# A change to a kernel

A Trainium2 kernel in Tile. Each change is traced through the code before it is run; then its result is given, and at the end why.

## The inputs

From the reference program:

~~~python
D_MODEL = 1024
BATCH = 1
SEQ = 2048
DEPTH = 1
DEC_BATCH = 1
DEC_SEQ = 64
PAST_LEN = 256
CHUNK = 64
Q_BLOCK = 128
MLA_HEADS = 8
MLA_NOPE = 64
MLA_ROPE = 32
MLA_QK = MLA_NOPE + MLA_ROPE
MLA_V = 64
MLA_Q_RANK = 384
MLA_KV_RANK = 256
ROPE_THETA = 10000.0
GLA_HEADS = 4
GLA_DK = 64
GLA_DV = 128
GLA_GATE_RANK = 16
GLA_TAU = 16.0
MIX_WIDTH = MLA_HEADS * MLA_V + GLA_HEADS * GLA_DV
FFN_DIM = 2816
CONV_W = 3
EPS = 1e-6
COL_SIZES = (MLA_Q_RANK, MLA_KV_RANK, MLA_ROPE, GLA_HEADS * GLA_DK, GLA_HEADS * GLA_DK,
             GLA_HEADS * GLA_DV, GLA_GATE_RANK, GLA_HEADS * GLA_DV)
IN_COLS = (MLA_Q_RANK + MLA_KV_RANK + MLA_ROPE + 2 * GLA_HEADS * GLA_DK
           + GLA_HEADS * GLA_DV + GLA_GATE_RANK + GLA_HEADS * GLA_DV)
kernel_name = 'hybrid_mla_gla_convffn_stream_step'
_drawn_inputs = setup_inputs
def setup_inputs(seed: int = 0) -> dict:
    key = jax.random.key(seed)
    ks = list(jax.random.split(key, 32))
    def nrm(i, shape, s=1.0):
        return jax.random.normal(ks[i], shape, jnp.float32) * s
    def gain(i, n):
        return 1.0 + nrm(i, (DEPTH, n), 0.02)
    return {
        'x_prompt': nrm(0, (BATCH, SEQ, D_MODEL)),
        'x_sample': nrm(1, (DEC_BATCH, DEC_SEQ, D_MODEL)),
        'c_prompt': nrm(2, (BATCH, D_MODEL)),
        'c_sample': nrm(3, (DEC_BATCH, D_MODEL)),
        'cache_ckv': nrm(4, (DEPTH, DEC_BATCH, PAST_LEN, MLA_KV_RANK)),
        'cache_kpe': nrm(5, (DEPTH, DEC_BATCH, PAST_LEN, MLA_ROPE)),
        'state_gla': nrm(6, (DEPTH, DEC_BATCH, GLA_HEADS, GLA_DK, GLA_DV)),
        'state_ffn_conv': nrm(7, (DEPTH, DEC_BATCH, CONV_W - 1, FFN_DIM)),
        'w_ada': nrm(8, (DEPTH, D_MODEL, 6 * D_MODEL), 0.5 * D_MODEL ** -0.5),
        'b_ada': nrm(9, (DEPTH, 6 * D_MODEL), 0.02),
        'g_norm1': gain(10, D_MODEL),
        'w_in': nrm(11, (DEPTH, D_MODEL, IN_COLS), D_MODEL ** -0.5),
        'g_qa': gain(12, MLA_Q_RANK),
        'w_uq': nrm(13, (DEPTH, MLA_Q_RANK, MLA_HEADS * MLA_QK), MLA_Q_RANK ** -0.5),
        'g_qn': gain(14, MLA_QK),
        'g_kva': gain(15, MLA_KV_RANK),
        'w_ukv': nrm(16, (DEPTH, MLA_KV_RANK, MLA_HEADS * (MLA_NOPE + MLA_V)), MLA_KV_RANK ** -0.5),
        'g_kn': gain(17, MLA_QK),
        'w_a2': nrm(18, (DEPTH, GLA_GATE_RANK, GLA_HEADS * GLA_DK), GLA_GATE_RANK ** -0.5),
        'b_a2': nrm(19, (DEPTH, GLA_HEADS * GLA_DK), 0.1),
        'g_gla': gain(20, GLA_DV),
        'w_out': nrm(21, (DEPTH, MIX_WIDTH, D_MODEL), MIX_WIDTH ** -0.5),
        'g_norm2': gain(22, D_MODEL),
        'w_up': nrm(23, (DEPTH, D_MODEL, 2 * FFN_DIM), D_MODEL ** -0.5),
        'w_conv': nrm(24, (DEPTH, CONV_W, FFN_DIM), CONV_W ** -0.5),
        'b_conv': nrm(25, (DEPTH, FFN_DIM), 0.02),
        'w_down': nrm(26, (DEPTH, FFN_DIM, D_MODEL), FFN_DIM ** -0.5),
    }
def setup_inputs(seed=0):
    import zlib
    import numpy as np
    out = dict(_drawn_inputs(seed))
    spreads = {}
    factors = {'cache_ckv': 3.493,
     'cache_kpe': 6.719,
     'g_qa': 8.0,
     'w_uq': 3.264,
     'g_qn': 8.0,
     'g_kva': 3.025,
     'g_kn': 8.0,
     'g_gla': 8.0,
     'g_norm2': 2.818,
     'b_conv': 8.0}
    for name, (base, spread) in spreads.items():
        noise = np.random.default_rng([zlib.crc32(name.encode()), seed]).standard_normal(out[name].shape)
        drawn = base * np.exp(spread * noise) if base else spread * noise
        out[name] = __import__('jax').numpy.asarray(drawn.astype(out[name].dtype))
    for name, factor in factors.items():
        out[name] = (out[name] * factor).astype(out[name].dtype)
    return out
~~~

## The kernel

This version passes the check below. Parts that the changes do not touch are left out, as marked.

~~~python
from contextlib import ExitStack
import numpy as np
import concourse.bacc as _bacc
import concourse.bass as bass
import concourse.tile as tile
from concourse import mybir
from concourse._compat import with_exitstack
from concourse.bass_utils import run_bass_kernel_spmd as _run
F32 = mybir.dt.float32
F32R = mybir.dt.float32r
BF16 = mybir.dt.bfloat16
U8 = mybir.dt.uint8
# ... lines 13 to 17 left out
P = 128
D = 1024
KD = D // P
SEQ = 2048
SMP = 64
PAST = 256
NT = SEQ // P
TOK = SEQ + SMP
KEYS = SEQ + PAST + SMP
# ... lines 27 to 29 left out
ROPE = 32
QK = NOPE + ROPE
QR = 384
KVR = 256
GH = 4
GDK = 64
GDV = 128
GR = 16
FF = 2816
NF = FF // P
EPS = 1e-6
SCALE = QK ** -0.5
C_KV = QR
C_GQ = QR + KVR + ROPE
C_GV = C_GQ + 512
C_LR = C_GV + 512
IN_COLS = C_LR + GR + 512
LEVELS = (64, 32, 16, 8, 4, 2, 1)
AHEAD = 2
# ... lines 49 to 55 stand in the diff
    tc: tile.TileContext,
    x_prompt, x_sample, c_prompt, c_sample, cache_ckv, cache_kpe, state_gla, state_ffn_conv,
    w_ada, b_ada, g_norm1, w_in, g_qa, w_uq, g_qn, g_kva, w_ukv, g_kn, w_a2, b_a2, g_gla,
    w_out, g_norm2, w_up, w_conv, b_conv, w_down,
    c_ident, c_fold, c_rope, c_sums, c_masks, c_hide,
    y_prompt, y_sample, ckv_prompt, kpe_prompt, gla_prompt, conv_prompt,
    ckv_sample, kpe_sample, gla_sample, conv_sample,
):
    nc = tc.nc
    V, S, G, T, Q = nc.vector, nc.scalar, nc.gpsimd, nc.tensor, nc.sync
    cst = ctx.enter_context(tc.tile_pool(name="cst", bufs=1))
    dr = ctx.enter_context(tc.tile_pool(name="dr", bufs=1, space=DRAM))
    ps = ctx.enter_context(tc.tile_pool(name="ps", bufs=8, space=PSUM))
    sm = ctx.enter_context(tc.tile_pool(name="sm", bufs=4))
    def bank():
        return ps.tile([P, 512], F32, tag="bank", name="bank")
    def const(shape, name, dt=F32):
        return cst.tile(shape, dt, tag=name, name=name)
    def split(hi, lo, src, hi_eng="act", lo_eng=None):
        if hi_eng == "act":
            S.copy(hi, src)
        else:
            V.tensor_copy(hi, src)
        (lo_eng or V).tensor_tensor(lo, src, hi.bitcast(F32), op=ALU.subtract)
    def mm3(out, lhs, rhs, first, last):
        pairs = ((lhs[0], rhs[0]), (lhs[0], rhs[1]), (lhs[1], rhs[0]))
        for i, (a, b) in enumerate(pairs):
            T.matmul(out, a, b, start=first and i == 0, stop=last and i == 2)
    def rsqrt(dst, src, scale, bias, n, w):
        m = sm.tile([P, w], F32, tag=f"ms{w}", name="ms")
        V.tensor_scalar(m[:n], src, scale, bias, op0=ALU.mult, op1=ALU.add)
        G.tensor_tensor(dst, m[:n], mhalf[:n, :w], op=ALU.pow)
    ident = const([P, P], "ident")
    Q.dma_start(ident, c_ident)
    mhalf = const([P, 8], "mhalf")
    G.memset(mhalf, -0.5)
    hT_d = [dr.tile([P, KD, P if t < NT else SMP], F32, tag=f"hTd{t}", name=f"hT_d{t}") for t in range(NT + 1)]
    qT_d = dr.tile([HM, QK, TOK], F32, tag="qTd", name="qT_d")
    kT_d = dr.tile([HM, QK, KEYS], F32, tag="kTd", name="kT_d")
    v_d = dr.tile([HM, P, NKT, 64], F32, tag="vd", name="v_d")
    mix_d = [dr.tile([512 if g < 4 else SMP, D], F32, tag=f"mixd{g}", name=f"mix_d{g}") for g in range(5)]
    x1_d = dr.tile([TOK, D], F32, tag="x1d", name="x1_d")
    comb_d = [dr.tile([P, 8, 4, 64], F32, tag=f"combd{t}", name=f"comb_d{t}") for t in range(4, NT)]
# ... lines 99 to 105 stand in the diff
        n, c0 = ((16, 0), (21, 16))[i]
        pt = bank()
        T.transpose(pt[:, :n], rows[i], ident[:n, :n])
        V.tensor_copy(cols[:, c0:c0 + n], pt[:, :n])
# ... lines 110 to 115 stand in the diff
    with tc.issue_after(silu.ins):
        S.preload_act_table_set("natural_log_exp_and_others")
    ones2 = const([P, 2, 2], "ones2", F32R)
    onesf = const([P, 2, 2], "onesf")
    V.memset(onesf, 0.0)
    for s in range(2):
        V.memset(onesf[:, s, s:s + 1], 1.0)
    V.tensor_copy(ones2, onesf)
    gqk_col = const([QK, 1], "gqk_col")
    fold = const([P, 64], "fold")
    def gains(pool):
        rows.append(pool.tile([21, P], F32, tag="rows1", name="rows1", bufs=1))
        V.memset(rows[1], 0.0)
        Q.dma_start(rows[1][0:8], as_rows(g_norm1))
        Q.dma_start(rows[1][8:16], as_rows(g_norm2))
        Q.dma_start(rows[1][16:19], as_rows(g_qa))
        Q.dma_start(rows[1][19:20, :NOPE], g_qn[:, :NOPE])
        Q.dma_start(rows[1][20:21, :NOPE], g_kn[:, :NOPE])
        Q.dma_start(fold, c_fold)
# ... lines 135 to 137 left out
        V.scalar_tensor_tensor(gqk_col[:NOPE], cols[:NOPE, 35:36], SCALE, cols[:NOPE, 36:37],
                               op0=ALU.mult, op1=ALU.mult)
        yield
    mod_a = [const([P, KD, 2], f"mod_a{i}") for i in range(2)]
    mod_b = [const([P, KD, 2], f"mod_b{i}") for i in range(2)]
    def ada_bias(pool, ci):
        bb = pool.tile([2, 512], F32, tag="ada_b", name="ada_b", bufs=2)
        Q.dma_start(bb, b_ada[:, ci * 512:(ci + 1) * 512].partition_broadcast(2))
# ... lines 146 to 150 left out
    def ada_rows(pool, ci, po, bb):
        mod, half = divmod(ci, 2)
        row = pool.tile([2, 512], F32, tag="ada_r", name="ada_r", bufs=2)
        V.tensor_tensor(row, po[:2, :], bb, op=ALU.add)
        if mod in (2, 5):
            Q.dma_start(gate_d[mod // 3, :, half * 512:(half + 1) * 512], row)
# ... lines 157 to 159 left out
        pc = bank()
        for j in range(4):
            T.transpose(pc[:, 2 * j:2 * j + 2], row[:, j * P:(j + 1) * P], ident[:2, :2])
        src = pc[:, :8].rearrange("p (j s) -> p j s", s=2)
        ks = slice(half * 4, half * 4 + 4)
        if is_scale:
            gcol = cols[:, 16 + 8 * i + half * 4:16 + 8 * i + half * 4 + 4]
            for s in range(2):
                V.scalar_tensor_tensor(mod_a[i][:, ks, s], src[:, :, s], 1.0, gcol, op0=ALU.add, op1=ALU.mult)
        else:
            V.tensor_copy(mod_b[i][:, ks, :], src)
    def ada_first(pool, mod):
        bbs = [ada_bias(pool, 2 * mod + i) for i in range(2)]
        ws = []
        for k in range(KD):
            w = stage(pool)
            Q.dma_start(w, w_ada[k * P:(k + 1) * P, mod * D:(mod + 1) * D])
            ws.append(w)
        yield
        po = [bank(), bank()]
        for k in range(KD):
            for i in range(2):
                T.matmul(po[i][:2, :], cs[:, k, :], ws[k][:, i * 512:(i + 1) * 512], start=k == 0, stop=k == KD - 1)
        yield
        gens_ = [ada_rows(pool, 2 * mod + i, po[i], bbs[i]) for i in range(2)]
# ... lines 185 to 187 left out
        run(*gens_)
    def stage(pool):
        return pool.tile([P, D], F32, tag="wst", name="wst", bufs=10)
    def ada_later(pool, cis):
        for ci in cis:
            bb = ada_bias(pool, ci)
            acc_ = [pool.tile([P, 512], F32, tag=f"ada_acc{s}", name=f"ada_acc{s}") for s in range(2)]
            for k in range(KD):
                w = ada_w(pool, ci, k, 4)
                for s in range(2):
                    if k == 0:
                        V.tensor_scalar(acc_[s], w, cs[:, k, s:s + 1], None, op0=ALU.mult)
                    else:
                        V.scalar_tensor_tensor(acc_[s], w, cs[:, k, s:s + 1], acc_[s], op0=ALU.mult, op1=ALU.add)
# ... lines 202 to 204 left out
            po = bank()
            for s in range(2):
                parts = [pool.tile([P, 512], F32R, tag="wst", name=f"ada_p{i}", bufs=4) for i in range(2)]
                split(*parts, acc_[s], lo_eng=G)
                for i in range(2):
                    T.matmul(po[:2, :], ones2[:, s, :], parts[i], start=s + i == 0, stop=s + i == 2)
            yield from ada_rows(pool, ci, po, bb)
            yield
    def run(*gens):
        for g in gens:
            for _ in g:
                pass
    def norm_rows(pool, x, n, bufs=1):
        junk = pool.tile([P, D], BF16, tag="junk", name="junk", bufs=1)
        ss = sm.tile([P, 1], F32, tag="ss", name="ss")
        S.activation(junk[:n], x[:n], AF.Square, accum_out=ss[:n])
        r = sm.tile([P, 1], F32, tag="r", name="r")
        rsqrt(r[:n], ss[:n], 1.0 / D, EPS, n, 1)
        xn = pool.tile([P, D], F32, tag="xn", name="xn", bufs=bufs)
        V.tensor_scalar(xn[:n], x[:n], r[:n], None, op0=ALU.mult)
        return xn
    def modulate_T(xn, n, i, seq, hT):
        for half in range(2):
            pt = bank()
            for j in range(4):
                k = half * 4 + j
                T.transpose(pt[:, j * n:(j + 1) * n], xn[:n, k * P:(k + 1) * P], ident[:n, :n])
            for j in range(4):
                k = half * 4 + j
                a, b = mod_a[i][:, k, seq:seq + 1], mod_b[i][:, k, seq:seq + 1]
                if j % 2:
                    S.activation(hT[:, k, :n], pt[:, j * n:(j + 1) * n], AF.Identity, scale=a, bias=b)
                else:
                    V.tensor_scalar(hT[:, k, :n], pt[:, j * n:(j + 1) * n], a, b, op0=ALU.mult, op1=ALU.add)
    c_g = ctx.enter_context(ExitStack())
    G_COLS = ((1024, 272), (0, 512), (512, 512), (1296, 256))
    w_g = {}
    def alloc_wg(pool, c, ks):
        w = G_COLS[c][1]
        for i in range(2):
            t_ = pool.tile([P, len(ks), w], F32R, tag=f"w_g{c}_{ks[0]}_{i}", name=f"w_g{c}_{ks[0]}_{i}")
            for j, k in enumerate(ks):
                w_g[c, k, i] = t_[:, j]
    def load_wg(pool, c, k, bufs):
        c0, w = G_COLS[c]
        s = pool.tile([P, 512], F32, tag="wst", name="wst", bufs=bufs)
        Q.dma_start(s[:, :w], w_in[k * P:(k + 1) * P, C_GQ + c0:C_GQ + c0 + w])
        split(w_g[c, k, 0], w_g[c, k, 1], s[:, :w])
    b_ = {}
    wh = None
    def gla_tile(t, n, seq, src, pos0, tok0):
        hT = wh.tile([P, KD, P], F32, tag="hT", name="hT")
        Q.dma_start(hT[:, :, :n], hT_d[t])
        hs = [wh.tile([P, KD, P], F32R, tag=f"hs{i}", name=f"hs{i}", bufs=2) for i in range(2)]
        split(hs[0][:, :, :n], hs[1][:, :, :n], hT[:, :, :n])
        yield "load"
        pr = {}
        def proj(c, k0, k1):
            c0, w = G_COLS[c]
            if k0 == 0:
                pr[c] = bank()
            for k in range(k0, k1):
                mm3(pr[c][:n, :w], [hs[i][:, k, :n] for i in range(2)],
                    [w_g[c, k, i] for i in range(2)], k == 0, k == KD - 1)
# ... lines 269 to 273 left out
        og = b_.get("wk", wh).tile([P, 512], F32, tag="og", name="og")
# ... lines 275 to 282 left out
        wk = b_["wk"]
        pt = bank()
# ... lines 285 to 315 left out
        pt = bank()
# ... lines 317 to 323 left out
        a_sb = b_["att"][2 if seq else t % 2]
# ... lines 325 to 355 left out
        gate = sg.rearrange("p (h e) -> p h e", e=GDV)
# ... lines 357 to 379 left out
        po = [bank(), bank()]
# ... lines 381 to 422 left out
        for dst, src, w in ((sums, c_sums, 3), (masks, c_masks, 4)):
# ... lines 424 to 429 left out
    with ExitStack() as c1:
        w1 = c1.enter_context(tc.tile_pool(name="w1", bufs=1))
        st = c1.enter_context(tc.tile_pool(name="st1", bufs=2))
        wk = c1.enter_context(tc.tile_pool(name="wk1", bufs=1))
        c_u = c1.enter_context(ExitStack())
        wu = c_u.enter_context(tc.tile_pool(name="wu", bufs=1))
# ... lines 436 to 450 left out
        def heads_T(src, n, dst_dram, tok0, scale):
            o = wk.tile([QK, HM, P], F32, tag="headT", name="headT", bufs=1)
            for half in range(2):
                pt = bank()
# ... lines 455 to 466 left out
        def keys(ckv, kpe, n, tab, kt):
# ... lines 468 to 475 left out
            pt = bank()
# ... lines 477 to 481 left out
            po = [bank(), bank()]
# ... lines 483 to 511 left out
        def mla_tile(t, n, seq, src, pos0, tok0):
# ... lines 513 to 552 left out
            pt = bank()
# ... lines 554 to 592 left out
        with tc.tile_pool(name="st0", bufs=2, side="right") as st0:
# ... lines 594 to 644 left out
        for t in range(len(tiles) + 2):
            at = lambda i: gens[i] if 0 <= i < len(tiles) else iter(())
# ... lines 647 to 679 left out
    def after_projections():
        nonlocal wr
        wr = c_r.enter_context(tc.tile_pool(name="wr", bufs=2, side="right"))
        for i in range(2):
            kk0.append(wr.tile([QK + 4, KEYS], F32R, tag=f"kk0_{i}", name=f"kk0_{i}", bufs=1))
            qq0.append(wr.tile([QK + 4, 512], F32R, tag=f"qq0_{i}", name=f"qq0_{i}", bufs=1))
        hide = []
        for i in range(2):
            hide.append(wr.tile([QK + 4, 512], F32, tag="qkst", name="hide", bufs=2))
# ... lines 689 to 707 left out
        for c0 in range(0, KEYS, 512):
# ... lines 709 to 727 left out
    def unit(h, kk, vv, tok0, nq, qn, key0, widths, masked):
# ... lines 729 to 734 left out
        def scores(i, c):
            w = widths[i]
            nt = -(-w // P)
# ... lines 738 to 743 left out
            po = bank()
            qs = [qq[j][:QK, i * qn:(i + 1) * qn] for j in range(2)]
            ks = [kk[j][:QK, key0 + a:key0 + b] for j in range(2)]
            rows = QK + 4 if masked and c == nch - 1 else QK
# ... lines 748 to 765 left out
        def turn(j):
# ... lines 767 to 769 left out
            pt = bank()
# ... lines 771 to 791 left out
        def close():
            oT = wk.tile([P, 512], F32, tag="oT", name="oT", bufs=1)
            S.copy(oT[:, :nq * qn], box["o"][:, :nq * qn])
            l = sm.tile([P, 4], F32, tag="l", name="l")
            V.tensor_reduce(l[:qn, :nq], ls[:qn, :nq, :nch], axis=AX.X, op=ALU.add)
            rl = sm.tile([P, 4], F32, tag="rl", name="rl")
            V.reciprocal(rl[:qn, :nq], l[:qn, :nq])
            box["c"] = oT, rl
        def finish():
# ... lines 801 to 804 left out
            ob = wk.tile([P, 4, 64], F32, tag="ob", name="ob")
# ... lines 806 to 849 left out
    def stream_values():
        late = []
# ... lines 852 to 874 left out
    with ExitStack() as c2:
# ... lines 876 to 884 left out
        wk = c2.enter_context(tc.tile_pool(name="wk2", bufs=1))
        for i in range(3):
            V.memset(att[i], 0.0)
        G.memset(ke, 0.0)
        G.memset(qe, 0.0)
# ... lines 890 to 894 left out
        b_.update(wk=wk, att=att, e=e, ke=ke, kl7=kl7, qe=qe, q0=q0, st=(st_p, st_s))
        gens = gla
        ada = ada_later(wk, range(4, 12))
        for t in range(len(tiles) + 1):
            g = gens[t] if t < len(tiles) else iter(())
            prev = gens[t - 1] if t else iter(())
            nxt = gens[t + 1] if t + 1 < len(tiles) else iter(())
# ... lines 902 to 906 left out
            if t == len(tiles):
                fill = lambda: step(tail.pop(0)) if tail else None
# ... lines 909 to 912 left out
            for _ in range(2):
# ... lines 914 to 920 left out
            for _ in range(4):
                if t != NT or _ < AHEAD // 2:
# ... lines 923 to 925 left out
                step(ada) if _ % 2 else None
# ... lines 927 to 929 left out
            if t == NT:
                for _ in range(AHEAD, KD, 2):
                    step(g)
                c_g.close()
                first_head = after_projections()
                tail = [first_head if c == "h" else s_steps for c in TAIL]
        run(first_head, ada)
# ... lines 937 to 939 left out
    c4 = ctx.enter_context(ExitStack())
    w3 = c4.enter_context(tc.tile_pool(name="w3", bufs=1))
    w_o = [[w3.tile([P, D], F32R, tag=f"w_o{i}_{k}", name=f"w_o{i}_{k}") for i in range(2)] for k in range(KD)]
    gt, wk4, h2 = {}, None, {}
    def out_tile(t, n, seq, src, pos0, tok0):
        mx = w3.tile([P, D], F32, tag="mx", name="mx", bufs=1)
        Q.dma_start(mx[:n], mix_d[tok0 // 512][tok0 % 512:tok0 % 512 + n])
        yield "load"
        wk = wk4
        if t in (0, 4, NT):
            gt[seq] = gate_rows(wk, 0, seq, "gate")
        x = wk.tile([P, D], F32, tag="x", name="x", bufs=1)
        Q.dma_start(x[:n], src)
        mT = [wk.tile([P, KD, P], F32R, tag=f"mT{i}", name=f"mT{i}", bufs=2) for i in range(2)]
        for half in range(2):
            pt = bank()
            for j in range(4):
                k = half * 4 + j
                T.transpose(pt[:, j * n:(j + 1) * n], mx[:n, k * P:(k + 1) * P], ident[:n, :n])
            hs_ = slice(half * 4, half * 4 + 4)
            split(mT[0][:, hs_, :n], mT[1][:, hs_, :n], pt[:, :4 * n].rearrange("p (j t) -> p j t", t=n))
        yield "mT"
        po = [bank(), bank()]
        for k in range(KD):
            for c in range(2):
                mm3(po[c][:n], [mT[i][:, k, :n] for i in range(2)],
                    [w_o[k][i][:, c * 512:(c + 1) * 512] for i in range(2)], k == 0, k == KD - 1)
        yield "proj"
        x1 = wk.tile([P, D], F32, tag="x1", name="x1", bufs=1)
        for c in range(2):
            cc = slice(c * 512, (c + 1) * 512)
            V.tensor_tensor(x1[:n, cc], po[c][:n], gt[seq][:n, cc], op=ALU.mult)
        V.tensor_tensor(x1[:n], x1[:n], x[:n], op=ALU.add)
        Q.dma_start(x1_d[tok0:tok0 + n], x1[:n])
# ... lines 974 to 977 left out
        for kh in range(2):
            pt = bank()
            for j in range(4):
                k = kh * 4 + j
                T.transpose(pt[:, j * n:(j + 1) * n], xn[:n, k * P:(k + 1) * P], ident[:n, :n])
            for j in range(4):
                k = kh * 4 + j
                a, b = mod_a[1][:, k, seq:seq + 1], mod_b[1][:, k, seq:seq + 1]
                dst = comb[:, kh:kh + 3:2, j, :hn]
                v = pt[:, j * n:(j + 1) * n].rearrange("p (y c) -> p y c", y=2)
                if j % 2:
                    S.activation(dst, v, AF.Identity, scale=a, bias=b)
                else:
                    V.tensor_scalar(dst, v, a, b, op0=ALU.mult, op1=ALU.add)
        c_ = lambda s: comb[:, s, :, :hn]
        G.tensor_tensor(c_(4), c_(2), c_(0), op=ALU.subtract)
        G.tensor_tensor(c_(5), c_(3), c_(4), op=ALU.subtract)
        G.tensor_tensor(c_(6), c_(3), c_(2), op=ALU.subtract)
        G.tensor_tensor(c_(7), c_(1), c_(5), op=ALU.subtract)
        if t < 4 or seq:
            c0 = 64 * (4 if seq else t)
            for m, s in PRODUCTS:
                split(h2[m][0][:, :, c0:c0 + hn], h2[m][1][:, :, c0:c0 + hn], c_(s), lo_eng=G if m > 4 else V)
        else:
            Q.dma_start(comb_d[t - 4], comb)
        yield "done"
    otiles = tiles[:4] + tiles[NT:] + tiles[4:NT]
    outs = [out_tile(*ti) for ti in otiles]
    with ExitStack() as c3:
        wk = c3.enter_context(tc.tile_pool(name="wk3", bufs=2))
        LEAD = 12.0
        c3.enter_context(tc.manual_schedule(engines={mybir.EngineType.PE,mybir.EngineType.Activation}))
        more = True
        while more:
            blocked = exps and alive[0] >= NPR
            if not blocked and (ta * 0.86 / 0.64 <= tb + LEAD or not ready and not open_[0]):
                d = next(s_steps, None)
                more = d is not None
                ta += d or 0.0
            else:
                tb += next(v_steps) or 0.0
        next(outs[0])
        for _ in range(2):
            while next(v_steps) is not None:
                pass
            for _ in range(8):
                next(v_steps)
    c_r.close()
    c5 = ctx.enter_context(ExitStack())
    hp = c5.enter_context(tc.tile_pool(name="hp", bufs=1, side="right"))
    def moving(m):
        h2[m] = [hp.tile([P, 4, HW], F32R, tag=f"h2_{m}_{i}", name=f"h2_{m}_{i}") for i in range(2)]
    for m, s in PRODUCTS:
        moving(m)
    def gate_rows(pool, g, s, tag):
        o = pool.tile([P, D], F32, tag=tag, name="gate", bufs=1)
        Q.dma_start(o, gate_d[g, s:s + 1].partition_broadcast(P))
        return o
# ... lines 1036 to 1075 stand in the diff
            pt = bank()
            T.transpose(pt[:, :n], src[:n], ident[:n, :n])
            V.tensor_copy(dst.rearrange("p j f -> p (j f)"), pt[:, :n])
        g2.append(gate_rows(fw, 1, 0, "gate"))
    with ExitStack() as c6:
        wk = wk4 = c6.enter_context(tc.tile_pool(name="wk4", bufs=2, side="right"))
        next(outs[0])
        for t in range(len(tiles) + 1):
            g = outs[t] if t < len(tiles) else iter(())
            prev = outs[t - 1] if t else iter(())
            nxt = outs[t + 1] if t + 1 < len(tiles) else iter(())
            next(nxt, None)
            next(g, None)
            if t == 0:
                next(g)
# ... lines 1091 to 1249 stand in the diff
    ident = np.eye(P, dtype=np.float32)
    fold = np.concatenate([np.eye(64, dtype=np.float32)] * 2, 0)
    inv = (np.float32(1.0) / (np.float32(10000.0) ** (np.arange(16, dtype=np.float32) / np.float32(16)))).astype(np.float32)
    ang = np.arange(SEQ, dtype=np.float32)[:, None] * inv[None, :]
    c, s = np.cos(ang), np.sin(ang)
    rope = np.concatenate([c, c, -s, s], 1).astype(np.float32)
    u = np.arange(P)[:, None]
    c = np.arange(P)[None, :]
    sums = np.zeros((P, 9, P), np.float32)
    masks = np.zeros((P, 8, P), np.float32)
    sums[:, 0] = u <= c
    sums[:, 8] = u > c
    for l, h in enumerate(LEVELS):
        blk, first = c // (2 * h), (c % (2 * h)) < h
        ref = blk * 2 * h + h - 1
        sums[:, 1 + l] = np.where(first, (u > c) & (u <= ref), (u > ref) & (u <= c))
        masks[:, l] = (u // (2 * h) == blk) & ((u % (2 * h)) < h) & ~first
    masks[:, 7] = u == c
    hide = np.zeros((2, 4, 512), np.float32)
# ... lines 1269 to 1271 left out
    return {"c_ident": ident, "c_fold": fold, "c_rope": rope, "c_sums": sums, "c_masks": masks, "c_hide": hide}
OUTS = {
    "y_prompt": (SEQ, D), "y_sample": (SMP, D), "ckv_prompt": (SEQ, KVR), "kpe_prompt": (SEQ, ROPE),
    "gla_prompt": (GH, GDK, GDV), "conv_prompt": (2, FF), "ckv_sample": (SMP, KVR), "kpe_sample": (SMP, ROPE),
    "gla_sample": (GH, GDK, GDV), "conv_sample": (2, FF),
}
def _build(arrays):
    nc = _bacc.Bacc("TRN2", target_bir_lowering=False, num_devices=1)
    aps = {n: nc.dram_tensor(n, a.shape, mybir.dt.from_np(a.dtype), kind="ExternalInput").ap()
# ... lines 1281 to 1287 left out
def _arrays(inputs):
    out = {}
    for n, a in inputs.items():
# ... lines 1291 to 1293 left out
        elif n in ("cache_ckv", "cache_kpe", "state_gla", "state_ffn_conv"):
# ... lines 1295 to 1299 left out
def kernel(**inputs):
# ... lines 1301 to 1303 left out
    lead = {"y_prompt": 1, "y_sample": 1}
    return tuple(np.asarray(res[n]).reshape((1,) * lead.get(n, 2) + OUTS[n]) for n in OUTS)
~~~

## The check

Each version is built for the chip and then run in the instruction-level simulator with its race detector on. The run must end, and the outputs must be finite and agree with the reference within bounds. A version can fail by a data race, a semaphore race, a deadlock, NaN or inf, wrong values, a read of memory that it has not written, or a refusal by the build. The simulator fills memory that was never written with NaN and refuses most reads of bytes that still belong to an earlier tile. Tile gives a tile its slot at its first write; tiles of one tag take their slots in the order in which the code first writes them, while other ready work may be reordered; a deadlock over slots is found when the kernel is built.

## Change 1, to the kernel above

~~~diff
--- before.py
+++ after.py
@@ -49,7 +49,7 @@
 TAIL = 'hhhsshss'
 PASSES = ((0, 4, True), (4, 6, False), (10, 6, False))
 HW = 384
-PRODUCTS = ((1, 0), (6, 5), (5, 4), (7, 6), (2, 1), (3, 3), (4, 7))
+PRODUCTS = ((1, 0), (6, 5), (2, 1), (5, 4), (3, 3), (7, 6), (4, 7))
 @with_exitstack
 def kernel_body(
     ctx: ExitStack,
@@ -99,7 +99,8 @@
     gate_d = dr.tile([2, 2, D], F32, tag="gated", name="gate_d")
     tiles = [(t, P, 0, x_prompt[t * P:(t + 1) * P], t * P, t * P) for t in range(NT)]
     tiles.append((NT, SMP, 1, x_sample, PAST, SEQ))
-    rows = [const([16, P], "rows0")]
+    c_0 = ExitStack()
+    rows = [c_0.enter_context(tc.tile_pool(name="r0", bufs=1)).tile([16, P], F32, tag="rows0", name="rows0")]
     as_rows = lambda a: a.rearrange("o (k p) -> (o k) p", p=P)
     cols = const([P, 37], "cols")
     def rows_to_cols(i):
@@ -110,6 +111,7 @@
     Q.dma_start(rows[0][0:8], as_rows(c_prompt))
     Q.dma_start(rows[0][8:16], as_rows(c_sample))
     rows_to_cols(0)
+    c_0.close()
     cs = const([P, KD, 2], "cs")
     for s in range(2):
         silu = S.activation(cs[:, :, s], cols[:, 8 * s:8 * s + 8], AF.Silu)
@@ -1036,40 +1038,35 @@
     c7 = ctx.enter_context(ExitStack())
     fw = fcol = hist = None
     g2 = []
-    def stationary(f):
-        raw = []
-        for c0 in (f * P, FF + f * P):
-            s = fw.tile([P, KD, P], F32, tag="fst", name="fst", bufs=3)
-            Q.dma_start(s, w_up[:, c0:c0 + P].rearrange("(k p) f -> p k f", p=P))
-            raw.append(s)
-        sd = fw.tile([P, D], F32, tag="fst", name="fst", bufs=3)
-        Q.dma_start(sd, w_down[f * P:(f + 1) * P])
-        a11, a12, a21, a22 = raw[0][:, :4], raw[0][:, 4:], raw[1][:, :4], raw[1][:, 4:]
-        s1, s2, s3, s4 = [fw.tile([P, 4, P], F32, tag="sraw", name="sraw", bufs=5) for _ in range(4)]
-        G.tensor_tensor(s1, a21, a22, op=ALU.add)
-        G.tensor_tensor(s2, s1, a11, op=ALU.subtract)
-        G.tensor_tensor(s3, a11, a21, op=ALU.subtract)
-        G.tensor_tensor(s4, a12, s2, op=ALU.subtract)
-        src = {1: a11, 2: a12, 3: s4, 4: a22, 5: s1, 6: s2, 7: s3}
-        wd = [fw.tile([P, D], F32R, tag=f"wd{i}", name=f"wd{i}", bufs=2) for i in range(2)]
-        out = {"d": wd}
-        yield out
-        for n, (m, s) in enumerate(PRODUCTS):
-            out[m] = [fw.tile([P, 4, P], F32R, tag=f"wu{m}_{i}", name=f"wu{m}_{i}") for i in range(2)]
-            split(*out[m], src[m], lo_eng=G if m in (3, 5, 6) else V)
-            if n == 3:
-                split(*wd, sd)
-            yield out
+    def load_rows(f):
+        s = fw.tile([P, D], F32, tag="fst", name="fst", bufs=4)
+        Q.dma_start(s, w_down[f * P:(f + 1) * P])
+        return s
+    def load_cols(c0):
+        s = fw.tile([P, KD, P], F32, tag="fst", name="fst", bufs=4)
+        Q.dma_start(s, w_up[:, c0:c0 + P].rearrange("(k p) f -> p k f", p=P))
+        return s
+    def two(tag, shape=(P, 4, P), bufs=1):
+        return [fw.tile(list(shape), F32R, tag=f"{tag}{i}", name=f"{tag}{i}", bufs=bufs) for i in range(2)]
+    def block_sum(raw, n):
+        a11, a12, a21, a22 = raw["a"][:, :4], raw["a"][:, 4:], raw["g"][:, :4], raw["g"][:, 4:]
+        raw[n] = s = fw.tile([P, 4, P], F32, tag="sraw", name="sraw", bufs=4)
+        x, y, op = {5: (a21, a22, ALU.add), 6: (raw.get(5), a11, ALU.subtract),
+                    7: (a11, a21, ALU.subtract), 3: (a12, raw.get(6), ALU.subtract)}[n]
+        G.tensor_tensor(s, x, y, op=op)
+    def block(raw, m):
+        return {1: lambda: raw["a"][:, :4], 2: lambda: raw["a"][:, 4:], 4: lambda: raw["g"][:, 4:]}.get(
+            m, lambda: raw[m])()
     def ffn_start():
         nonlocal fw, fcol, hist
         c4.close()
         fw = c7.enter_context(tc.tile_pool(name="fw", bufs=1))
         fcol = fw.tile([P, 4, NF], F32, tag="fcol", name="fcol")
         hist = fw.tile([P, 2, NF], F32, tag="hist", name="hist")
-        fr = fw.tile([4 * NF, P], F32, tag="sraw", name="fr", bufs=5)
+        fr = fw.tile([4 * NF, P], F32, tag="sraw", name="fr", bufs=4)
         Q.dma_start(fr[:3 * NF], w_conv.rearrange("j (f p) -> (j f) p", p=P))
         Q.dma_start(fr[3 * NF:], b_conv.rearrange("j (f p) -> (j f) p", p=P))
-        fh = fw.tile([4 * NF, P], F32, tag="sraw", name="fh", bufs=5)
+        fh = fw.tile([4 * NF, P], F32, tag="sraw", name="fh", bufs=4)
         Q.dma_start(fh[:2 * NF], state_ffn_conv.rearrange("j (f p) -> (j f) p", p=P))
         yield
         for src, dst, n in ((fr, fcol, 4 * NF), (fh, hist, 2 * NF)):
@@ -1091,159 +1088,247 @@
             if t == len(tiles) - 1:
                 start = ffn_start()
                 next(start)
-                weights = stationary(0)
-                w_f = next(weights)
+                raws = [{"a": load_cols(i * P), "g": load_cols(FF + i * P)} for i in range(2)]
+                for m in (5, 6, 7, 3):
+                    block_sum(raws[0], m)
             next(prev, None)
             next(nxt, None)
             if t == len(tiles):
-                run(start, weights)
+                run(start)
+                w_f = {}
+                for m, s in PRODUCTS:
+                    w_f[m] = two(f"wu{m}_")
+                    split(*w_f[m], block(raws[0], m), lo_eng=G if m in (3, 5, 6, 7) else V)
             next(prev, None)
     with ExitStack() as c8:
         wk = c8.enter_context(tc.tile_pool(name="wk5", bufs=1))
         halo = wk.tile([P, NF, 2], F32, tag="halo", name="halo")
         cout = [wk.tile([P, 2, NF], F32, tag=f"cout{s}", name=f"cout{s}") for s in range(2)]
-        def up(f, w, t0, nt, smp, behind):
-            np_ = nt * P
-            hp_ = nt * 64
-            cols_ = hp_ + (32 if smp else 0)
-            a_sb = wk.tile([P, 772], F32, tag="a_sb", name="a_sb")
-            if t0 == 0:
-                V.memset(a_sb[:, 0:2], 0.0)
-            else:
-                V.tensor_copy(a_sb[:, 0:2], halo[:, f, :])
+        acc = []
+        steps = [(p, f) for p in range(len(PASSES)) for f in range(NF)]
+        events = []
+        def at(t, fn, *args):
+            events.append((t, len(events), fn, args))
+        def parts(a, y, off, nt, smp):
+            np_, hp_ = nt * P, nt * 64
+            out = [(slice(0, hp_), a[:, off:off + np_].rearrange("p (t y c) -> p t y c", y=2, c=64)[:, :, y])]
             if smp:
-                V.tensor_copy(a_sb[:, np_ + 2:np_ + 4], hist[:, :, f])
-            def parts(a, y, off, gap):
-                out = [(slice(0, hp_), a[:, off:off + np_].rearrange("p (t y c) -> p t y c", y=2, c=64)[:, :, y])]
-                if smp:
-                    o = off + np_ + gap + 32 * y
-                    out.append((slice(hp_, hp_ + 32), a[:, o:o + 32].unsqueeze(1)))
-                return out
-            def cols3(a, s):
-                n = s.stop - s.start
-                return a[:, s].rearrange("p (t c) -> p t c", c=min(n, 64))
-            def product(m, b, first=True):
+                o = off + np_ + 2 + 32 * y
+                out.append((slice(hp_, hp_ + 32), a[:, o:o + 32].unsqueeze(1)))
+            return out
+        def cols3(a, s):
+            return a[:, s].rearrange("p (t c) -> p t c", c=min(s.stop - s.start, 64))
+        def slot(n, base, w, raw, raw_next, behind):
+            p, f = steps[n]
+            t0, nt, smp = PASSES[p]
+            cols_ = nt * 64 + (32 if smp else 0)
+            tot = nt * P + (SMP + 2 if smp else 0)
+            mm = 12 * (cols_ / 2.4 + 13) / 1000
+            o = {}
+            w_next = {}
+            seq = [1, 6, 2, 5, "d", 3, "d", 7, "d", 4] + ["d"] * 8
+            end, t = {}, base
+            def product(m, s, bank_of, first):
+                if first:
+                    o[bank_of] = bank()
+                b = o[bank_of]
                 for k in range(4):
                     for i, j in ((0, 0), (0, 1), (1, 0)):
                         T.matmul(b[:, :cols_], w[m][i][:, k], h2[m][j][:, k, :cols_],
                                  start=first and k + i + j == 0, stop=k == 3 and i == 1, skip_group_check=not first)
-                behind(m)
+            where = {1: ("b1", True), 6: ("b6", True), 2: ("b1", False), 5: ("b5", True), 3: ("b5", False),
+                     7: ("b7", True), 4: ("b7", False)}
+            for x in seq:
+                if x == "d":
+                    if behind:
+                        t = behind.pop(0)(t)
+                    elif n == 0:
+                        t += 1.0
+                else:
+                    at(t, product, x, 0, *where[x])
+                    t = end[x] = t + mm
+            after = t
+            behind.clear()
             def keep(name, b):
-                o = wk.tile([P, HW], F32, tag=name, name=name)
-                S.copy(o[:, :cols_], b[:, :cols_])
-                return o
-            b1, b6 = bank(), bank()
-            product(1, b1)
-            m1 = keep("m1", b1)
-            product(6, b6)
-            u2 = m1
-            V.tensor_tensor(u2[:, :cols_], m1[:, :cols_], b6[:, :cols_], op=ALU.add)
-            b5 = bank()
-            product(5, b5)
-            m5 = keep("m5", b5)
-            b7 = bank()
-            product(7, b7)
-            m7 = keep("m7", b7)
-            G.tensor_tensor(m7[:, :cols_], m7[:, :cols_], u2[:, :cols_], op=ALU.add)
-            G.tensor_tensor(m5[:, :cols_], m5[:, :cols_], m7[:, :cols_], op=ALU.add)
-            c22 = m5
-            product(2, b1, False)
-            for s, v in parts(a_sb, 0, 2, 2):
-                S.copy(v, cols3(b1, s))
-            product(3, b5, False)
-            for s, v in parts(a_sb, 1, 2, 2):
-                V.tensor_tensor(v, cols3(u2, s), cols3(b5, s), op=ALU.add)
-            cv = wk.tile([P, 768], F32, tag="cv", name="cv")
-            segs = [(0, np_, 0)] + ([(np_, SMP, 2)] if smp else [])
+                o[name] = wk.tile([P, HW], F32, tag=name, name=name)
+                S.copy(o[name][:, :cols_], o[b][:, :cols_])
+            def add_bank(b):
+                V.tensor_tensor(o["m1"][:, :cols_], o["m1"][:, :cols_], o[b][:, :cols_], op=ALU.add)
+            def sum_kept(a, b):
+                G.tensor_tensor(o[a][:, :cols_], o[a][:, :cols_], o[b][:, :cols_], op=ALU.add)
+            def border():
+                a = o["a"] = wk.tile([P, 772], F32, tag="a_sb", name="a_sb")
+                if t0 == 0:
+                    V.memset(a[:, 0:2], 0.0)
+                else:
+                    V.tensor_copy(a[:, 0:2], halo[:, f, :])
+                if smp:
+                    V.tensor_copy(a[:, nt * P + 2:nt * P + 4], hist[:, :, f])
+            def first_half():
+                for s, v in parts(o["a"], 0, 2, nt, smp):
+                    S.copy(v, cols3(o["b1"], s))
+            def second_half():
+                for s, v in parts(o["a"], 1, 2, nt, smp):
+                    V.tensor_tensor(v, cols3(o["m1"], s), cols3(o["b5"], s), op=ALU.add)
+            def border_out():
+                e = nt * P
+                V.tensor_copy(halo[:, f, :] if t0 + nt < NT else cout[0][:, :, f], o["a"][:, e:e + 2])
+                if smp:
+                    V.tensor_copy(cout[1][:, :, f], o["a"][:, tot:tot + 2])
             col = lambda j: fcol[:, j, f:f + 1]
-            for s, n, o in segs:
-                v, a = cv[:, s:s + n], a_sb[:, s + o:s + o + n + 2]
-                V.tensor_scalar(v, a[:, :n], col(0), col(3), op0=ALU.mult, op1=ALU.add)
-                V.scalar_tensor_tensor(v, a[:, 1:n + 1], col(1), v, op0=ALU.mult, op1=ALU.add)
-                V.scalar_tensor_tensor(v, a[:, 2:n + 2], col(2), v, op0=ALU.mult, op1=ALU.add)
-            if t0 + nt < NT:
-                V.tensor_copy(halo[:, f, :], a_sb[:, np_:np_ + 2])
-            else:
-                V.tensor_copy(cout[0][:, :, f], a_sb[:, np_:np_ + 2])
-            if smp:
-                V.tensor_copy(cout[1][:, :, f], a_sb[:, np_ + SMP + 2:np_ + SMP + 4])
-            tot = np_ + (SMP if smp else 0)
-            S.activation(cv[:, :tot], cv[:, :tot], AF.Gelu_apprx_tanh)
-            for s, v in parts(cv, 1, 0, 0):
-                G.tensor_tensor(v, v, cols3(c22, s), op=ALU.mult)
-            product(4, b7, False)
-            V.tensor_tensor(u2[:, :cols_], u2[:, :cols_], b7[:, :cols_], op=ALU.add)
-            for s, v in parts(cv, 0, 0, 0):
-                V.tensor_tensor(v, v, cols3(u2, s), op=ALU.mult)
-            u = [wk.tile([P, 768], F32R, tag=f"u{i}", name=f"u{i}", bufs=2) for i in range(2)]
-            split(u[0][:, :tot], u[1][:, :tot], cv[:, :tot])
-            return u
-        def down(f, u, wd, t0, nt, smp):
-            if f == 0:
-                acc.clear()
-                acc.extend(wk.tile([P, D], F32, tag=f"acc{i}", name=f"acc{i}") for i in range(nt + smp))
-            for i in range(nt + smp):
-                n = P if i < nt else SMP
-                po = [bank(), bank()]
-                ts_ = slice(i * P, i * P + n)
-                for a, b in ((0, 0), (0, 1), (1, 0)):
+            def tap0():
+                o["cv"] = wk.tile([P, 768], F32, tag="cv", name="cv")
+                S.activation(o["cv"][:, :tot], o["a"][:, :tot], AF.Identity, scale=col(0), bias=col(3))
+            def tap(j):
+                v = o["cv"][:, :tot]
+                V.scalar_tensor_tensor(v, o["a"][:, j:j + tot], col(j), v, op0=ALU.mult, op1=ALU.add)
+            def gelu():
+                S.activation(o["cv"][:, :tot], o["cv"][:, :tot], AF.Gelu_apprx_tanh)
+            def gated(y, name, eng):
+                for s, v in parts(o["cv"], y, 0, nt, smp):
+                    eng.tensor_tensor(v, v, cols3(o[name], s), op=ALU.mult)
+            def u_hi():
+                o["u"] = [wk.tile([P, 768], F32R, tag=f"u{i}", name=f"u{i}", bufs=2) for i in range(2)]
+                S.copy(o["u"][0][:, :tot], o["cv"][:, :tot])
+            def lo(out, src, eng):
+                eng.tensor_tensor(out[1], src, out[0].bitcast(F32), op=ALU.subtract)
+            def u_lo():
+                u = o["u"]
+                V.tensor_tensor(u[1][:, :tot], o["cv"][:, :tot], u[0][:, :tot].bitcast(F32), op=ALU.subtract)
+            at(base + .5, border)
+            at(end[1] + .1, keep, "m1", "b1")
+            at(end[6] + .1, add_bank, "b6")
+            at(end[2] + .1, first_half)
+            at(end[5] + .1, keep, "m5", "b5")
+            at(end[3] + .1, second_half)
+            at(end[3] + .9, tap0)
+            at(end[3] + .95, border_out)
+            at(end[3] + 2.7, tap, 1)
+            at(end[3] + 3.7, tap, 2)
+            at(end[3] + 4.8, gelu)
+            at(end[7] + .1, keep, "m7", "b7")
+            at(end[7] + .6, sum_kept, "m7", "m1")
+            at(end[7] + 1.7, sum_kept, "m5", "m7")
+            at(max(end[7] + 2.8, end[3] + 5.7), gated, 1, "m5", G)
+            at(end[4] + .1, add_bank, "b7")
+            at(end[4] + .65, gated, 0, "m1", V)
+            at(end[4] + 1.3, u_hi)
+            at(after + 1.3, u_lo)
+            def rows():
+                o["sd"] = load_rows(f)
+            def rows_hi():
+                o["wd"] = two("wd", (P, D))
+                S.copy(o["wd"][0], o["sd"])
+            at(base + 2, rows)
+            at(after + .3, rows_hi)
+            at(after + 2.5, lambda: lo(o["wd"], o["sd"], V))
+            if raw is not None:
+                for i, m in enumerate((5, 6)):
+                    at(base + .5 + 1.3 * i, block_sum, raw, m)
+                for i, m in enumerate((7, 3)):
+                    at(end[6] + 2.1 + 1.3 * i, block_sum, raw, m)
+                def hi(m):
+                    w_next[m] = two(f"wu{m}_")
+                    S.copy(w_next[m][0], block(raw, m))
+                delay = {1: .6, 6: .2, 2: .6, 5: .6, 3: 1.8, 7: 2.1, 4: .2}
+                for m, _ in PRODUCTS:
+                    g = m in (3, 5, 6, 7)
+                    late = {7: max(end[7] + 3.7, end[3] + 6.6), 4: after + 3.7}.get(m, end[m] + delay[m] + .6)
+                    at(end[m] + delay[m], hi, m)
+                    at(late, lambda m=m, g=g: lo(w_next[m], block(raw, m), G if g else V))
+            if raw_next is not None:
+                g_ = (f + 2) % NF
+                def load_next(k):
+                    raw_next[k] = load_cols(g_ * P + (FF if k == "g" else 0))
+                at(end[2] + 2.5, load_next, "a")
+                at(after - 1, load_next, "g")
+            if f == NF - 1 and p + 1 < len(PASSES):
+                for m, s in PRODUCTS:
+                    pieces = []
+                    def fetch(i, s=s, pieces=pieces):
+                        x = fw.tile([P, 2, 4, 64], F32, tag="h2st", name="h2st", bufs=3)
+                        for j in range(2):
+                            Q.dma_start(x[:, j], comb_d[PASSES[p + 1][0] - 4 + i + j][:, s])
+                        pieces.append(x)
+                    view = lambda a, i: a[:, :, i * 64:i * 64 + P].rearrange("p k (t c) -> p k t c", c=64)
+                    def piece_hi(i, m=m, pieces=pieces):
+                        if i == 0:
+                            moving(m)
+                        S.copy(view(h2[m][0], i), pieces[i // 2].rearrange("p t k c -> p k t c"))
+                    def piece_lo(i, m=m, pieces=pieces):
+                        (G if i == 4 else V).tensor_tensor(
+                            view(h2[m][1], i), pieces[i // 2].rearrange("p t k c -> p k t c"),
+                            view(h2[m][0], i).bitcast(F32), op=ALU.subtract)
+                    for i in range(0, 6, 2):
+                        at(end[m] - 4 + i / 2, fetch, i)
+                        at(end[m] + 1.2 + i / 2, piece_hi, i)
+                        at(end[m] + 2 + i / 2, piece_lo, i)
+            def down_tile(i, t):
+                rows_ = P if i < nt else SMP
+                c0 = i * P if i < nt else nt * P + 2
+                def products():
+                    if f == 0 and i == 0:
+                        acc.clear()
+                        acc.extend(wk.tile([P, D], F32, tag=f"acc{j}", name=f"acc{j}") for j in range(nt + smp))
+                    o["po", i] = po = [bank(), bank()]
+                    for a, b in ((0, 0), (0, 1), (1, 0)):
+                        for c in range(2):
+                            T.matmul(po[c][:rows_], o["u"][a][:, c0:c0 + rows_],
+                                     o["wd"][b][:, c * 512:(c + 1) * 512], start=a + b == 0, stop=a == 1)
+                def add():
+                    o["acc", i] = acc[i]
                     for c in range(2):
-                        T.matmul(po[c][:n], u[a][:, ts_], wd[b][:, c * 512:(c + 1) * 512],
-                                 start=a + b == 0, stop=a == 1)
-                for c in range(2):
-                    cc = slice(c * 512, (c + 1) * 512)
-                    if f == 0:
-                        S.copy(acc[i][:n, cc], po[c][:n])
-                    else:
-                        V.tensor_tensor(acc[i][:n, cc], acc[i][:n, cc], po[c][:n], op=ALU.add)
+                        cc = slice(c * 512, (c + 1) * 512)
+                        x, y = acc[i][:rows_, cc], o["po", i][c][:rows_]
+                        if f == 0:
+                            S.copy(x, y)
+                        else:
+                            V.tensor_tensor(x, x, y, op=ALU.add)
+                at(t, products)
+                t += 6 * .232
+                at(t + .1, add)
                 if f == NF - 1:
-                    finish_tile(acc[i], n, t0 + i if i < nt else NT)
-                yield
-        def finish_tile(a, n, t):
-            gate = g2[0]
-            if t == NT:
-                gate = fw.tile([P, D], F32, tag="fst", name="gs", bufs=3)
-                Q.dma_start(gate[:n], gate_d[1, 1:2].partition_broadcast(n))
-            xs = fw.tile([P, D], F32, tag="fst", name="xs", bufs=3)
-            Q.dma_start(xs[:n], x1_d[t * P:t * P + n])
-            (V if t >= 10 and t < NT else G).tensor_tensor(a[:n], a[:n], gate[:n], op=ALU.mult)
-            V.tensor_tensor(a[:n], a[:n], xs[:n], op=ALU.add)
-            Q.dma_start(y_sample if t == NT else y_prompt[t * P:t * P + n], a[:n])
-        def reload(m, s, t0):
-            moving(m)
-            for i in range(0, 6, 2):
-                st_ = fw.tile([P, 2, 4, 64], F32, tag="sraw", name="h2st", bufs=5)
-                for j in range(2):
-                    Q.dma_start(st_[:, j], comb_d[t0 - 4 + i + j][:, s])
-                view = lambda a: a[:, :, i * 64:i * 64 + P].rearrange("p k (t c) -> p k t c", c=64)
-                split(view(h2[m][0]), view(h2[m][1]), st_.rearrange("p t k c -> p k t c"),
-                      lo_eng=G if i == 2 else V)
-        acc = []
-        pend = iter(())
-        steps = [(p, f) for p in range(len(PASSES)) for f in range(NF)]
-        for p, f in steps:
-            t0, nt, smp = PASSES[p]
-            nxt_w = stationary((f + 1) % NF) if (p, f) != steps[-1] else iter(())
-            w_next = next(nxt_w, None)
-            done = []
-            def behind(m):
-                next(nxt_w, None)
-                if f == NF - 1 and p + 1 < len(PASSES):
-                    reload(m, dict(PRODUCTS)[m], PASSES[p + 1][0])
-                done.append(m)
-                if len(done) > 1:
-                    next(pend, None)
-            u = up(f, w_f, t0, nt, smp, behind)
-            run(pend)
-            pend = down(f, u, w_f["d"], t0, nt, smp)
-            w_f = w_next
-        for s, dst in ((0, conv_prompt), (1, conv_sample)):
-            pt = bank()
-            T.transpose(pt[:2 * NF, :P], cout[s].rearrange("p j f -> p (j f)"), ident)
-            ob = wk.tile([P, 768], F32, tag="cv", name="ob")
-            V.tensor_copy(ob[:2 * NF, :P], pt[:2 * NF, :P])
-            Q.dma_start(dst.rearrange("j (f p) -> (j f) p", p=P), ob[:2 * NF, :P])
-        run(pend)
+                    tile_ = t0 + i if i < nt else NT
+                    def residual():
+                        o["gate"] = g2[0]
+                        if i == nt:
+                            o["gate"] = fw.tile([P, D], F32, tag="fst", name="gs", bufs=4)
+                            Q.dma_start(o["gate"][:rows_], gate_d[1, 1:2].partition_broadcast(rows_))
+                        o["xs", i] = fw.tile([P, D], F32, tag="fst", name="xs", bufs=4)
+                        Q.dma_start(o["xs", i][:rows_], x1_d[tile_ * P:tile_ * P + rows_])
+                    def gate_():
+                        a = o["acc", i][:rows_]
+                        (V if n + 1 == len(steps) or i % 2 else G).tensor_tensor(a, a, o["gate"][:rows_], op=ALU.mult)
+                    def finish_():
+                        a = o["acc", i][:rows_]
+                        V.tensor_tensor(a, a, o["xs", i][:rows_], op=ALU.add)
+                        Q.dma_start(y_sample if i == nt else y_prompt[tile_ * P:tile_ * P + rows_], a)
+                    at(t - 4, residual)
+                    at(t + 1.4, gate_)
+                    at(t + 2.5 if n + 1 == len(steps) or i % 2 else t + 4, finish_)
+                return t
+            return after, w_next, [lambda t, i=i: down_tile(i, t) for i in range(nt + smp)]
+        base, behind = 0.0, []
+        for n in range(len(steps)):
+            raw = raws[n + 1] if n + 1 < len(steps) else None
+            raws.append({})
+            base, w_f, behind = slot(n, base, w_f, raw, raws[n + 2] if n + 2 < len(steps) else None, behind)
+        def conv_state():
+            for s, dst in ((0, conv_prompt), (1, conv_sample)):
+                pt = bank()
+                T.transpose(pt[:2 * NF, :P], cout[s].rearrange("p j f -> p (j f)"), ident)
+                ob = wk.tile([P, 768], F32, tag="cv", name="ob")
+                V.tensor_copy(ob[:2 * NF, :P], pt[:2 * NF, :P])
+                Q.dma_start(dst.rearrange("j (f p) -> (j f) p", p=P), ob[:2 * NF, :P])
+        base += 1.0
+        for i, d in enumerate(behind):
+            if i == 2:
+                at(base + .01, conv_state)
+            base = d(base)
+        c8.enter_context(tc.manual_schedule(engines={
+            mybir.EngineType.PE, mybir.EngineType.Activation, mybir.EngineType.DVE, mybir.EngineType.Pool}))
+        for _, _, fn, args in sorted(events, key=lambda e: e[:2]):
+            fn(*args)
     c7.close()
     c5.close()
 def _constants():
~~~

### Trace

1. Hunks in order.
- `PRODUCTS` is reordered, with the same seven pairs.
- `rows0` moves from `cst` to a pool `r0`, closed by `c_0.close()` after `rows_to_cols(0)`.
- `stationary` goes. `load_rows`, `load_cols`, `two`, `block_sum` and `block` come. Tag `fst` goes 3 to 4 slots, `sraw` 5 to 4, `wd` and `wu*` use one slot.
- The prologue loads `raws[0]` and `raws[1]` (four `fst` tiles) and splits `raws[0]`.
- `up`/`down`/`finish_tile`/`reload` become timed events, sorted by `(t, index)` and issued under `manual_schedule` for PE, Activation, DVE and Pool. Tags: `bank`, `fst`, `sraw`, `h2st`, `a_sb`, `cv`, `u*`, `acc*`.

2. `PRODUCTS` and `rows0`. `h2`, `moving` and the weights are keyed by `m`, so the order carries no index. `rows[0]` is read only by `rows_to_cols(0)` in the printed lines, and `gains` appends `rows[1]`. Both close.

3. Does the sample's two-column gap stay consistent? In pass 0, nt=4, so `a` holds 0..1 border, 2..513 prompt, `hist` at 514..515, and the sample at 516..579 (`o = off + np_ + 2 + 32 * y`, off=2). `tot` = 578. `tap(2)` reads up to column 579, the last written. `cv` columns 512..513 mix borders and are finite; the sample stands at 514, and `down_tile` uses `c0 = nt * P + 2` = 514. `border_out` reads 578..579. The geometry agrees, within the 772 and 768 widths.

4. Is the block algebra traced in a valid order? mm = 12*(cols/2.4+13)/1000, which is 1.60 in pass 0 and 2.08 later. `keep("m1")` at end[1]+.1 precedes product 2 at end[6]. `keep("m5")` at end[5]+.1 precedes product 3 only if the first "d" takes time: it takes 1.39 with a tile behind, 1.0 at n=0, and at n>0 five or six tiles stand behind. `second_half` and `sum_kept` still fall between `add_bank("b6")` and `add_bank("b7")`, as in the old order. No value is lost here.

5. PSUM banks. Live together at most are b1 or b7, b5 and two `po` pairs, under eight. Each `po` is read at t+.1 after its products. The count holds.

6. `sraw` at the prologue: `fr`, `fh`, then s5, s6 fill four slots; s7 and s3 wait for the transposes of `fr` and `fh` in `run(start)`. That part is not under the new manual schedule, and the transposes do not need s7. No cycle shows.

7. `fst` in an ordinary slot. At base, the previous raw's "g" and `sd` plus this raw's "a" and "g" are live. `rows` at base+2 waits for the old `sd`, released by the DVE `lo` at base+2.5. `load_next("a")` comes at end[2]+2.5, after raw "a" has its last read (block_sum 3 at end[6]+3.4, m=2 `lo` at end[2]+1.2). `load_next("g")` comes at after-1, with the previous raw's "g" slot free since base+3.7. Four suffice.

8. `fst` where residuals are added, at n=11 (base 0, mm 2.08). Ends: 1 at 2.08, 6 at 4.15, 2 at 6.23, 5 at 8.30; tile 0 ends 9.70; 3 at 11.77; tile 1 ends 13.16; 7 at 15.24; tile 2 ends 16.63; 4 at 18.71; tile 3 ends 20.10; tile 4 (the sample) ends 21.49. `residual` is at that end minus 4. `finish_` is at end+4 for even i, end+2.5 for odd i. From 8.73 on, raw "g", `sd` and the next raw's "a" hold three slots; only one is left for the `xs` tiles. xs1 waits for finish 0 (13.70) and is used at 15.66; xs2 is used at 20.63; xs3 is used at 22.60; then gs takes that slot. xs4 can take `sd`'s slot, freed by the DVE at 23.99, before its finish at 25.49. The "g" load then can take raw "g", freed at 25.19. Pool waits at `block_sum(5)`, but those two DVE releases do not wait for Pool. This slot gets through.

9. The same at n=22, with six tiles of pass 1 behind. Times as above, except tile 4 (prompt) ends 21.49 and tile 5 ends 22.88, so after = 22.88. Order of `fst` first writes: sd 2.0, xs0 5.70, next "a" 8.73, xs1 9.16, xs2 12.63, xs3 16.10, xs4 17.49, xs5 18.88, next "g" 21.88. xs4 gets its slot when finish 3 runs (22.60). What frees a slot for xs5?
- xs4: `finish_` of i=4 (even) at 21.49+4 = 25.49, DVE.
- `sd`: `at(after + 2.5, lambda: lo(o["wd"], o["sd"], V))` = 25.38, DVE.
- raw "g": m=4 `lo` at after+3.7 = 26.58, DVE.
- next "a": read in slot 23, through `lo` on DVE at still later times.

xs5's own reader is `finish_` of i=5 (odd): t+2.5 with t = 22.88, i.e. 25.38, DVE. It ties with the `lo` of wd: `after = t` is the very value tile 5 returned, and the remaining "d" entries add nothing as `behind` is empty. The tie goes to the smaller index, and `finish_` was registered inside the `seq` loop, ahead of the `lo`. So DVE order is finish 5, then wd `lo`, finish 4, m=4 `lo`.

10. Follow it: finish 5 waits for the DMA into xs5; that DMA waits for a slot; every slot is released only by a DVE instruction behind finish 5. DVE is named in `manual_schedule`, so the order is fixed. Could an earlier release be missed? xs0 to xs3 went to xs1 to xs4 in turn; raw "a" (released 7.55) went to the next "a" or its predecessor in order; four slots are held by raw "g", `sd`, next "a", xs4. The cycle is closed.

11. The tail after the loop. `base += 1.0`, so the first `products` stand at after+1.0, while `u_lo` is at after+1.3 and the `lo` of wd at after+2.5. Tile 0 reads `o["u"][1]` and `o["wd"][1]` before their first write, and tile 1 (after+2.39) reads `wd[1]` before it too. This is a second fault, a read of unwritten memory, at n=32's down products.

12. Weighing. Two faults stand. The slot cycle at n=22 is earlier in the schedule and is one that the build finds; the unwritten read lies after it in the tail, and whether the builder objects to it earlier is not shown in the printed lines. The forecast is a deadlock over `fst` slots at build, with the unwritten read of `wd[1]` and `u[1]` as the alternative.

Verdict before the run: it deadlocks (chance of passing: 3 in 100).

### Result

The version deadlocked.

~~~text
DeadlockException: Deadlock detected!
Tile h2st_28393 (needed by I-28394, InstDMACopy from kernel.py::1251) is waiting for a slot of tag 'h2st' (without tag= or offset=, a tile's tag is its name) of pool 'fw' (bufs=3); all of that tag's slots are held by h2st_28357, h2st_28372, h2st_28388.
Tile xs_23899 (needed by I-23900, InstDMACopy from kernel.py::1298) is waiting for a slot of tag 'fst' of pool 'fw' (bufs=4); all of that tag's slots are held by fst_23719, fst_23751, fst_23825, xs_23857.
If the tiles on a line above must be live at the same time, raise bufs= for their tag or give some of them another tag.
  line 1387, in kernel: nc = _build(arrays)
  line 1369, in _build: with tile.TileContext(nc, schedule_with_timeline_sim=True) as tc:
~~~

## Trying a fix

`xs_23899`, the fourth residual in slot n=22 (`NF` is 22), waits for `fst`. Its holders are raw "g", `sd`, next "a" and `xs_23857`, tile 2's residual. Tile 2's `finish_` must free the last, after `gate_` at 18.03. But tile 4's `residual`, at 17.49, has already overwritten the shared `o["gate"]` with `gs`, queued behind `xs_23899`: the cycle. `h2st_28393` is later prefetch. A repair needs one gate per tile; more slots would leave a half-written gate. Two neighbouring slips: at n=44, `finish_` of tile 5 ties at `after + 2.5` with the `lo` that frees `sd` for it, so that `lo` moves to `after + 2`. After the loop, products at `after + 1.0` precede `u_lo` and the `lo` of `wd`, so `base` moves by 3.0.

~~~diff
--- before.py
+++ after.py
@@ -1222,5 +1222,5 @@
             at(base + 2, rows)
             at(after + .3, rows_hi)
-            at(after + 2.5, lambda: lo(o["wd"], o["sd"], V))
+            at(after + 2, lambda: lo(o["wd"], o["sd"], V))
             if raw is not None:
                 for i, m in enumerate((5, 6)):
@@ -1291,13 +1291,13 @@
                     tile_ = t0 + i if i < nt else NT
                     def residual():
-                        o["gate"] = g2[0]
+                        o["gate", i] = g2[0]
                         if i == nt:
-                            o["gate"] = fw.tile([P, D], F32, tag="fst", name="gs", bufs=4)
-                            Q.dma_start(o["gate"][:rows_], gate_d[1, 1:2].partition_broadcast(rows_))
+                            o["gate", i] = fw.tile([P, D], F32, tag="fst", name="gs", bufs=4)
+                            Q.dma_start(o["gate", i][:rows_], gate_d[1, 1:2].partition_broadcast(rows_))
                         o["xs", i] = fw.tile([P, D], F32, tag="fst", name="xs", bufs=4)
                         Q.dma_start(o["xs", i][:rows_], x1_d[tile_ * P:tile_ * P + rows_])
                     def gate_():
                         a = o["acc", i][:rows_]
-                        (V if n + 1 == len(steps) or i % 2 else G).tensor_tensor(a, a, o["gate"][:rows_], op=ALU.mult)
+                        (V if n + 1 == len(steps) or i % 2 else G).tensor_tensor(a, a, o["gate", i][:rows_], op=ALU.mult)
                     def finish_():
                         a = o["acc", i][:rows_]
@@ -1321,5 +1321,5 @@
                 V.tensor_copy(ob[:2 * NF, :P], pt[:2 * NF, :P])
                 Q.dma_start(dst.rearrange("j (f p) -> (j f) p", p=P), ob[:2 * NF, :P])
-        base += 1.0
+        base += 3.0
         for i, d in enumerate(behind):
             if i == 2:
~~~

Tile 2 now multiplies by `g2[0]`, so its `finish_` frees a slot for the fourth residual. At n=44 the `lo` at 24.88 frees `sd` before `finish_` of tile 5 at 25.38. The tail reads `u` and `wd` after both halves are written. No tile or byte is added. The risk is the tight `fst` order at n=22, where Pool waits in `block_sum(5)` until DVE frees raw "g" at 25.19, and left-out lines. A pass is more likely than not. Chance of passing: 77 in 100.

The patched version passed the check.

The pass confirms that the build completes and the outputs agree once the patch is in; the patched version was not run on a chip. The patch cures the fault. The events after the loop now start at `base += 3.0` instead of 1.0; these times set only the order in which instructions are issued. No run tested the gate key, the earlier `lo` of `wd` or the later tail alone, so the two neighbouring slips are recounted from the code, not proven.

## Why change 1 failed

The events of one slot share the dictionary `o`, and they run in order of time, not in order of tile. A key that several tiles set therefore holds the value of the latest set before the read. The fixed order of DVE and Pool then turns a wrong value into a wait that no reordering can relieve: raw "g", `sd` and the next "a" each have a `lo` on DVE that stands behind tile 2's `finish_`.

Before the change, `gate` was a local name in `finish_tile` and was used at once.

Two more rules bear on the neighbouring slips, whose effects no run showed alone. Where the order of an engine is fixed, the instruction that frees the slot a tile waits for must not stand behind that tile's reader on the engine. A product must be issued after both halves of its operands are written.

On a chip. The build stops while the instructions are being ordered, so no program exists and nothing reaches a chip.

The trace in hindsight. Step 8 decided it wrongly: "This slot gets through" is false, because it follows the slots of the `xs` tiles but not the key `o["gate"]` that `gate_` reads.

`NF` is 2816/128 = 22, so step 8's "n=11" is 22, step 9's "n=22" is 44 and step 11's "n=32" is 65. Step 12's "n=22" is 44 too: that cycle does lie ahead of the tail reads, but behind the reported one. Step 10's "released only by a DVE instruction" is not exact: the next "a" is last read on Pool, by `block_sum` 3.

Step 9's tie recounts, with the `lo` of `wd` and `finish_` of tile 5 both at 25.38. In the patched version that `lo` stands at 24.88. Step 11's tail reads recount too: the last write they need then falls at after+2, ahead of the first products at after+3.0. Neither was run alone.

To carry over. When straight-line code becomes events sorted by time, check every key of a shared dictionary that several tiles set: list the times of each set and each read, and see which tile's value, and which slot, the read then waits on.
